# A change to a kernel

A Trainium2 kernel in raw Bass. Each change is traced through the code before it is run; then its result is given, and at the end why.

## The inputs

From the reference program:

~~~python
D_MODEL = 1024
BATCH = 1
SEQ = 512
DEPTH = 2
MLA_HEADS = 4
MLA_Q_LORA = 256
MLA_KV_LORA = 128
MLA_D_NOPE = 128
MLA_D_ROPE = 64
MLA_D_V = 128
ROPE_THETA = 10000.0
DIFF_HEADS = 4
DIFF_D_QK = 64
DIFF_D_V = 2 * DIFF_D_QK
SSD_HEADS = 16
SSD_HEAD_DIM = 64
SSD_D_INNER = SSD_HEADS * SSD_HEAD_DIM
SSD_GROUPS = 4
SSD_STATE = 128
SSD_CONV = 4
SSD_CHUNK = 128
SSD_CONV_DIM = SSD_D_INNER + 2 * SSD_GROUPS * SSD_STATE
D_MIX = MLA_HEADS * MLA_D_V + DIFF_HEADS * DIFF_D_V + SSD_D_INNER
IN_SIZES = (MLA_Q_LORA, MLA_KV_LORA, MLA_D_ROPE,
            DIFF_HEADS * 2 * DIFF_D_QK, DIFF_HEADS * 2 * DIFF_D_QK, DIFF_HEADS * DIFF_D_V,
            SSD_D_INNER, SSD_CONV_DIM, SSD_HEADS)
N_IN = sum(IN_SIZES)
MOE_GROUPS = 4
MOE_EXPERTS_PER_GROUP = 8
N_EXPERTS = MOE_GROUPS * MOE_EXPERTS_PER_GROUP
MOE_TOP_K = 2
D_EXPERT = 512
MOE_BLOCK = 128
Q_BLOCK = 128
NORM_EPS = 1e-6
SUBLN_EPS = 1e-5
kernel_name = 'hybrid_mla_diff_ssd_hmoe'
~~~

The reference program's inputs, by name, type and shape:

~~~text
x: float32 [1, 512, 1024]
c: float32 [1, 1024]
positions: int32 [1, 512]
w_ada: float32 [2, 1024, 6144]
b_ada: float32 [2, 6144]
norm1_w: float32 [2, 1024]
w_in: float32 [2, 1024, 5072]
mla_q_norm_w: float32 [2, 256]
mla_w_uq: float32 [2, 256, 768]
mla_kv_norm_w: float32 [2, 128]
mla_w_ukv: float32 [2, 128, 1024]
diff_lambda: float32 [2, 4, 64]
diff_subln_w: float32 [2, 128]
ssd_conv_w: float32 [2, 4, 2048]
ssd_conv_b: float32 [2, 2048]
ssd_dt_bias: float32 [2, 16]
ssd_a_log: float32 [2, 16]
ssd_d: float32 [2, 16]
ssd_norm_w: float32 [2, 1024]
w_out: float32 [2, 2048, 1024]
norm2_w: float32 [2, 1024]
router_w_group: float32 [2, 1024, 4]
router_b_group: float32 [2, 4]
router_w_expert: float32 [2, 1024, 32]
router_b_expert: float32 [2, 32]
exp_w_gate: float32 [2, 32, 1024, 512]
exp_w_up: float32 [2, 32, 1024, 512]
exp_w_down: float32 [2, 32, 512, 1024]
final_norm_w: float32 [1024]
~~~

## The kernel

This version passes the check below. Parts that the changes do not touch are left out, as marked.

~~~python
import math
from contextlib import ExitStack
import numpy as np
import concourse.bass as bass
from concourse import mybir
F32 = mybir.dt.float32
F32R = mybir.dt.float32r
BF16 = mybir.dt.bfloat16
I32 = mybir.dt.int32
U32 = mybir.dt.uint32
ALU = mybir.AluOpType
ACT = mybir.ActivationFunctionType
AX = mybir.AxisListType.X
P = 128
T, D, L = 512, 1024, 2
TT, KT = T // P, D // P
NH = 4
MQ, MKV, DN, DR, DV = 256, 128, 128, 64, 128
DQK = 64
SH, SP_, SG, SN_, SC = 16, 64, 4, 128, 4
DI = SH * SP_
NG, NE_G = 4, 8
NE = NG * NE_G
FE = 512
O_CQ, O_CKV, O_KPE, O_DQ, O_DK, O_DV, O_Z, O_XBC, O_DT = 0, 256, 384, 448, 960, 1472, 1984, 3008, 5056
N_IN = 5072
EPS, SUBEPS = 1e-6, 1e-5
NEG = -1.0e30
MLA_SCALE = (DN + DR) ** -0.5
DIFF_SCALE = DQK ** -0.5
SLOPES = [2.0 ** (-8.0 / NH * (h + 1)) for h in range(NH)]
NB_MAX = 42
PAIRS_MAX = 20
CH = 512
CHE = KT * CH
C_ID, C_U, C_SU, C_ONE, C_CM = 0, 128, 256, 384, 512
C_D4, C_D32, C_E32, C_K8, C_INV, C_PH, C_HALF = 1024, 1028, 1060, 1092, 1100, 1101, 1102
C_N = 1104 + 2
B_DTB, B_ALOG, B_D, B_RB, B_LAM, B_LI = 0, 16, 32, 48, 84, 340
B_N = 342
R_CW, R_CB, R_QN, R_KN, R_SUB, R_N = 0, 64, 80, 82, 83, 84
def shape_constants():
# ... lines 43 to 54 left out
    c[:, C_INV] = np.tile(inv, 4)
# ... lines 56 to 65 left out
    eids = np.tile(np.arange(48, dtype=np.int32)[None, :] % 32, (1, 1))
    return {"k_const": c, "k_pay": pay.reshape(P, -1), "k_table": table.reshape(P, -1), "k_lam": lam, "k_eid": eids}
def numbered(names):
    return {n: k for k, n in enumerate(names)}
SSD_FILL = [(n, m) for n in ("DQ", "DK", "DV") for m in range(4)]
DIFF_FILL = {2 * k: n for k, n in enumerate([("C", m) for m in range(4)] + [("A", j) for j in range(4, 9)])}
MLA_FILL = {4 + 4 * k: ("A", 9 + k) for k in range(3)}
def head_ends(u):
    return u >= 6 and (u - 6) % 4 == 0
ACC = numbered(
# ... lines 76 to 81 left out
TRN = numbered(["P"] + [("H", t, q) for t in range(TT) for q in range(2)] + [("T", m) for m in range(12)] + ["AT"]
               + [("Y", c, q) for c in range(TT) for q in range(2)])
CHUNKS = [("A", j) for j in range(4)] + [("I", j) for j in range(10)] + [("A", j) for j in range(4, 9)] + ["U"] + [("A", j) for j in range(9, 12)] \
    + [("O", j) for j in range(4)]
CHN = numbered(CHUNKS)
NCH = len(CHUNKS)
CHUNK_DMAS = {("I", 9): 3, "U": 7}
IN_COLS = [O_XBC, O_XBC + 512, O_XBC + 1024, O_XBC + 1536, O_Z, O_Z + 512, O_DQ, O_DK, O_DV, O_CQ]
def slot_count(n):
    return sum(16 * CHUNK_DMAS.get(CHUNKS[m], 1) for m in range(n % 2, n + 1, 2))
UNITS = 12
def unit_matrix(v):
    return (v // 2 + 2) % 6, v % 2, ("in", "out")[v >= 8]
SLOT_BASE = [slot_count(NCH - 1 if (NCH - 1) % 2 == s else NCH - 2) for s in range(2)] + [0] * 4
def hybrid_kernel(nc, x, c, positions, w_ada, b_ada, norm1_w, w_in, mla_q_norm_w, mla_w_uq, mla_kv_norm_w, mla_w_ukv,
# ... lines 97 to 100 left out
    with ExitStack() as ctx:
        at = {}
        def sb(name, shape, dt=F32):
            at[name] = (nc.sbuf_base + 31) // 32 * 32
            return ctx.enter_context(nc.sbuf_tensor(name, shape, dt))
        def sem(name):
            s = ctx.enter_context(nc.semaphore(name))
            layer_sems.append(s)
            return s
        def kept_sem(name):
            return ctx.enter_context(nc.semaphore(name))
        layer_sems = []
        RING = sb("ring", [P, 2, CHE])
        OV = sb("ov", [P, 4 * CHE])
        X = sb("x_sb", [P, TT, D])
        HT = sb("ht", [P, KT, T])
        MOD = sb("mod", [P, 6, D])
        YA = sb("ya", [P, 2, NH, T])
        F = sb("f_area", [P, 6144])
        TRIG = sb("trig", [P, T])
        CON = sb("con", [P, C_N])
        IDB = sb("ident_bf", [P, P], BF16)
        CMB = sb("causal_bf", [P, P], BF16)
        BC = sb("bc", [P, B_N])
        COLS = sb("cols", [P, R_N])
        COND = sb("cond", [P, KT])
        SM = sb("small", [P, 832])
        WDT = sb("w_dt", [P, KT, SH])
        WR = sb("w_router", [P, KT, NG + NE])
        PAY = sb("pay", [P, TT, 2, 4], I32)
        TBL = sb("tbl", [P, NB_MAX, 4], I32)
        EID = sb("eid", [1, 48], I32)
        ROWI = sb("row_idx", [P, 8], U32)
        GIDX = [sb(f"gidx{s}", [P, 1], U32) for s in range(2)]
        SIDX = [sb(f"sidx{s}", [P, 4], U32) for s in range(2)]
        SLOT = [RING[:, 0, :], RING[:, 1, :]] + [OV[:, j * CHE:(j + 1) * CHE] for j in range(4)]
        def ov(at, *shape):
            n = int(np.prod(shape))
            v = OV[:, at:at + n]
            return v if len(shape) == 1 else v.rearrange("p (a b) -> p a b", a=shape[0])
        def fa(at, *shape):
            n = int(np.prod(shape))
            v = F[:, at:at + n]
            return v if len(shape) == 1 else v.rearrange("p (a b) -> p a b", a=shape[0])
        XS, Z, BTOK, BT, CT = ov(0, TT, DI), ov(4096, TT, DI), ov(8192, TT, T), ov(10240, SG, T), ov(12288, SG, T)
        CV = [ov(14336, T), ov(14848, T)]
        SX = [ov(15360, T), ov(15872, T)]
        ST, XW, XD = fa(0, DI), fa(1024, DI), fa(2048, DI)
        MT = [fa(3072, 4, P), fa(3584, 4, P)]
        DQT, DKT = YA[:, 1], ov(14336, NH, T)
        DVT = YA[:, 0]
        CQT, CKVT, KPE, QN, QP, KN, VT = ov(0, 2, T), ov(1024, T), ov(1536, T), ov(2048, NH, T), ov(4096, NH, T), \
            ov(6144, NH, T), ov(8192, TT, T)
        PB = [ov(10240 + 512 * j, T) for j in range(4)]
        PT = ov(12288, TT, T)
        YT1, YT2, JSS = fa(4096, 512), fa(4608, 512), fa(5120, 256)
        ROT = fa(3072, T)
        DIST = fa(0, TT, T)
        SQB, RSB = fa(2048, T), fa(2560, T)
        POSR = fa(5632, T)
# ... lines 161 to 165 left out
        def rounded(name, region, first, *shape):
            return nc.alloc_sbuf_tensor_at(name, [P, *shape], F32R, offset=at[region] + 4 * first)
        def at_slot(j):
            return ("ring", j * CHE) if j < 2 else ("ov", (j - 2) * CHE)
        W_L = [rounded(f"w_low{j}", *at_slot(j), CHE) for j in range(6)]
        W_H = [rounded(f"w_high{k}", *(("f_area", 2048 * k) if k < 3 else ("mod", 0)), 2048) for k in range(4)]
        yaf = YA[:, :, :, :].rearrange("p a h t -> p (a h t)")
        htf = HT[:, :, :].rearrange("p k t -> p (k t)")
        XG, YB = [MOD[:, 2], MOD[:, 3]], [htf[:, 3072:4096], MOD[:, 4]]
        GS, HH = htf[:, 2048:2560], htf[:, 2560:3072]
        XG_H, XG_L = ([rounded(f"x_{part}{s}", "ya", 2048 * s + 1024 * k, KT, P) for s in range(2)]
                      for k, part in enumerate(("high", "low")))
        HH_H, HH_L = ([rounded(f"h_{part}{s}", "ht", 1024 * s + 512 * k, 4, P) for s in range(2)]
                      for k, part in enumerate(("high", "low")))
        CB = [yaf[:, 0:2048], yaf[:, 2048:4096], htf[:, 0:2048], htf[:, 2048:4096]]
        ID, UU, SU, ONE = (CON[:, a:a + P] for a in (C_ID, C_U, C_SU, C_ONE))
        def sm(at, *shape):
            n = int(np.prod(shape))
            v = SM[:, at:at + n]
            if len(shape) == 2:
                v = v.rearrange("p (a b) -> p a b", a=shape[0])
            return v
        SS, MS, RS = sm(0, TT), sm(4, TT), sm(8, TT)
        DTT, ADT, ACS, NACS, EACS, DEND, ETOT, STMP = (sm(16 + 64 * k, TT, SH) for k in range(8))
        ANEG = sm(528, SH)
        MX, NB_, SE, RR = sm(544, 4), sm(548, 4), sm(552, 4), sm(556, 4)
        LAM, LT, SUBW = sm(560, 1), sm(561, 2), sm(563, 1)
        SSG, MSG, RSG = (sm(768 + 16 * k, TT, SG) for k in range(3))
        POSQ = sm(816, TT)
        ACST = F[0:TT * SH, 5376:5504]
        LPR = F[:, 5120:5248]
        ROWS = F[0:R_N, 5504:5632]
        CROW = F[0:KT, 4096:4224]
        RM, RV, RP_, RW, R1, R2, R3, R4 = (sm(576 + 4 * k, TT) for k in range(8))
        GL, GE, PEN = sm(608, TT, NG), sm(624, TT, NG), sm(640, TT, NG)
        EL, LM, OH1, OH2, MM, POS, BLK, TMPE, ROWF = (YA[:, 1, k // 4, 128 * (k % 4):128 * (k % 4) + 128]
                                                      .rearrange("p (t e) -> p t e", t=TT) for k in range(9))
        OVS, OVE = (YA[:, 1, 3, 32 * k:32 * k + 32] for k in range(2))
        OVR = YA[0:32, 1, 3, 128:256]
        OVT = YA[0:32, 1, 3, 256:260]
        NPF = YA[0:1, 1, 3, 264:280]
        KCMP = YA[0:1, 1, 2, 256:512].rearrange("p (k e) -> p k e", k=8)
        PS = [ctx.enter_context(nc.psum_tensor(f"bank{b}", [P, 512], F32)) for b in range(8)]
# ... lines 209 to 220 left out
        s_pch = sem("s_pch")
# ... lines 222 to 281 left out
        s_xt = sem("s_xt")
# ... lines 283 to 288 left out
        s_hh = sem("s_hh")
# ... lines 290 to 292 left out
        s_ye = sem("s_ye")
        s_slot = [sem("s_slot0"), sem("s_slot1")]
        s_all = sem("s_all")
        s_cmb = [sem(f"s_cmb{t}") for t in range(TT)]
        s_gd = [kept_sem("s_gd0"), kept_sem("s_gd1")]
        s_sd = [kept_sem("s_sd0"), kept_sem("s_sd1")]
# ... lines 299 to 317 left out
        N_PAR = 16 * 16
        def acc_bank(name):
            n = ACC[name]
            return PS[n % 2], s_accf[n % 2], n // 2 + 1
        def tr_bank(name):
            n = TRN[name]
            return PS[2 + n % 2], s_trf[n % 2], n // 2 + 1
        def evacuated(eng, name):
            _, free, k = acc_bank(name)
            eng.wait_ge(free, k)
        def turned_out(eng, name):
            _, free, k = tr_bank(name)
            eng.wait_ge(free, k)
        def flat(v):
            return v.rearrange("p a b -> p (a b)")
        def last_group(n):
            name = CHUNKS[n]
            if name == "U":
                return s_acc, ACC[("V", 3)] + 1
            if name[0] == "A":
                return s_acc, ACC[name] + 1
            if name[0] == "O":
                return (s_oc, name[1] + 1) if name[1] < 3 else (s_o, TT)
            j = name[1]
            tile = (("X", 4 * j + 3) if j < 4 else ("Z", 4 * j - 13) if j < 6 else
                    (("DQ", "DK", "DV")[j - 6], 3) if j < 9 else ("C", 3))
            return s_acc, ACC[tile] + 1
        def tiles4(bank):
            return bank[:, :].rearrange("p (k j) -> p k j", k=4)
        def unit_of(buf, v, half=None):
            if half is None:
                return buf[:, :].rearrange("p (k n) -> p k n", k=4)
            if v % UNITS < 8:
                return buf[:, half * 2048:(half + 1) * 2048].rearrange("p (k n) -> p k n", k=4)
            return buf[:, :].rearrange("p (k n) -> p k n", k=4)[:, :, half * CH:(half + 1) * CH]
        def down_bank(v):
            return PS[(5, 6, 7, 5)[v - 8]]
        def more_pairs(eng):
            eng.wait_ge(s_eid, 1)
            return eng.value_load(EID[0:1, 41:42], min_val=15, max_val=PAIRS_MAX - 1)
        def pairs(eng):
            eng.wait_ge(s_eid, 1)
            return eng.value_load(EID[0:1, 40:41], min_val=16, max_val=PAIRS_MAX)
        @block.sync
        def _(sp):
# ... lines 363 to 369 left out
            with sp.Fori(0, L) as l:
                def rows(w, o, n):
                    return w[bass.ds(l, 1), :, o:o + n].rearrange("a (k p) n -> p (a k) n", p=P)
                def load_chunk(n):
                    name, dst, landed = CHUNKS[n], SLOT[n % 2], s_load[n % 2]
# ... lines 375 to 384 left out
                    elif name == "U":
                        uq = dst[:, 0:2048].rearrange("p (k h n) -> p k h n", k=2, h=NH)
                        for k in range(2):
                            src = mla_w_uq[bass.ds(l, 1), k * P:(k + 1) * P, :].rearrange("a p (h n) -> (a p) h n", h=NH)
                            for a, b, o in ((0, 192, 0), (192, 224, 160), (224, 256, 128)):
                                sp.dma_start(uq[:, k, :, a:b], src[:, :, o:o + b - a]).then_inc(landed, 16)
                        sp.dma_start(dst[:, 2048:3072],
                                     mla_w_ukv[bass.ds(l, 1)].rearrange("a p n -> (a p) n")).then_inc(landed, 16)
                    else:
                        j = name[1]
                        sp.dma_start(dst.rearrange("p (f n) -> p f n", f=4),
                                     w_out[bass.ds(l, 1), j * 512:(j + 1) * 512, :]
                                     .rearrange("a (f p) n -> p (a f) n", p=P)).then_inc(landed, 16)
                small = [(NW1, norm1_w[bass.ds(l, 1)].partition_broadcast(P)),
                         (ROWS[R_CW:R_CW + 64, :], ssd_conv_w[bass.ds(l, 1)].rearrange("a k (m p) -> (a k m) p", p=P)),
                         (ROWS[R_CB:R_CB + 16, :], ssd_conv_b[bass.ds(l, 1)].rearrange("a (m p) -> (a m) p", p=P)),
                         (ROWS[R_QN:R_QN + 2, :], mla_q_norm_w[bass.ds(l, 1)].rearrange("a (m p) -> (a m) p", p=P)),
                         (ROWS[R_KN:R_KN + 1, :], mla_kv_norm_w[bass.ds(l, 1)]),
                         (ROWS[R_SUB:R_SUB + 1, :], diff_subln_w[bass.ds(l, 1)]),
                         (BC[:, B_LAM:B_LAM + 256], diff_lambda[bass.ds(l, 1)].rearrange("a k d -> a (k d)").partition_broadcast(P)),
                         (WDT[:, :, :], rows(w_in, O_DT, SH)),
                         (WR[:, :, 0:NG], rows(router_w_group, 0, NG)),
                         (WR[:, :, NG:], rows(router_w_expert, 0, NE))]
                for at, n, w in ((B_DTB, SH, ssd_dt_bias), (B_ALOG, SH, ssd_a_log), (B_D, SH, ssd_d),
                                 (B_RB, NG, router_b_group), (B_RB + NG, NE, router_b_expert), (B_LI, 2, k_lam)):
                    small.append((BC[:, at:at + n], w[bass.ds(l, 1)].partition_broadcast(P)))
                assert 16 * len(small) == N_PAR
                load_chunk(0)
                for dst, src in small:
                    sp.dma_start(dst, src).then_inc(s_par, 16)
                def load_bias(a, b):
                    sp.dma_start(MOD[:, a:b, :].rearrange("p a n -> p (a n)"),
                                 b_ada[bass.ds(l, 1), a * D:b * D].partition_broadcast(P)).then_inc(s_bada, 16)
                load_bias(0, 2)
                for n in range(1, 4):
# ... lines 420 to 422 left out
                sp.dma_start(POSR.bitcast(I32), positions.partition_broadcast(P)).then_inc(s_pos, 16)
                sp.dma_start(TBL[:, :, :].rearrange("p k w -> p (k w)"), k_table).then_inc(s_tblini, 16)
                sp.wait_ge(s_tblini, 16)
                sp.dma_start(slot_table.rearrange("(p k) w -> p (k w)", p=P),
                             TBL[:, :, :].rearrange("p k w -> p (k w)")).then_inc(s_tblini, 16)
                for n in range(4, 8):
                    load_chunk(n)
                sp.wait_ge(s_n1done, 1)
                sp.dma_start(NW2, norm2_w[bass.ds(l, 1)].partition_broadcast(P)).then_inc(s_late, 16)
                sp.dma_start(SNW, ssd_norm_w[bass.ds(l, 1)].partition_broadcast(P)).then_inc(s_late, 16)
                for n in range(8, NCH):
                    load_chunk(n)
                def load_expert(m, e):
                    slot, kind = (m + 2) % 6, (0, 1, 0, 1, 2, 2)[m]
                    w = (exp_w_gate, exp_w_up, exp_w_down)[kind][bass.ds(l, 1), bass.ds(e, 1)]
                    sp.dma_start(SLOT[slot].rearrange("p (k n) -> p k n", k=4 if kind == 2 else KT),
                                 w.rearrange("a b (k p) n -> p (a b k) n", p=P)).then_inc(s_load[slot], 16)
# ... lines 440 to 449 left out
                for q in s_disp:
                    sp.wait_ge(q, 16)
                sp.dma_start(TBL[:, :, :].rearrange("p k w -> p (k w)"),
                             slot_table.rearrange("(p k) w -> p (k w)", p=P)).then_inc(s_tbl, 16)
                more = more_pairs(sp)
                with sp.Fori(0, more) as i:
                    e = [sp.value_load(EID[0:1, bass.ds(i * 2 + (2 + s), 1)], min_val=0, max_val=NE - 1) for s in range(2)]
                    for m in range(6):
                        s = (0, 0, 1, 1, 0, 1)[m]
# ... lines 459 to 461 left out
                for t in range(TT):
                    sp.dma_start(CB[t], expert_rows[t * 2 * P:(t + 1) * 2 * P, :].rearrange("(p s) d -> p (s d)", s=2)).then_inc(s_cmb[t], 16)
                sp.sem_inc(s_end, 1)
                sp.wait_ge(s_end, l * 5 + 5)
# ... lines 466 to 475 left out
        def _(pool):
            pool.wait_ge(s_con, 80)
            half = CON[:, C_HALF:C_HALF + 1]
            def rstd(dst, src, n, done):
                pool.tensor_tensor(dst, src, half.broadcast_to([P, n]), ALU.pow).then_inc(done, 1)
            with pool.Fori(0, L) as l:
                pool.wait_ge(s_ms, 1)
                rstd(RS, MS, TT, s_rs)
                for cc in range(TT):
                    pool.wait_ge(s_msg, cc + 1)
                    rstd(RSG[:, cc, :], MSG[:, cc, :], SG, s_rsg)
                for t in range(TT):
                    pool.wait_ge(s_ms, t + 2)
                    rstd(RS[:, t:t + 1], MS[:, t:t + 1], 1, s_rs)
                pool.wait_ge(s_tblini, 32)
                pool.wait_ge(s_row, 1)
                for t in range(TT):
                    for s in range(2):
                        k = 2 * t + s
                        pool.indirect_dma_start(slot_table, bass.IndirectOffsetOnAxis(ap=ROWI[:, k:k + 1], axis=0), PAY[:, t, s, :], None,
                                                bounds_check=P * NB_MAX - 1, oob_is_err=False).then_inc(s_disp[k], 16)
                for s in range(2):
                    pool.memset(XG[s], 0.0).then_inc(s_pch, 1)
                pool.wait_ge(s_pch, 2)
                pool.wait_ge(s_tbl, 16)
                pool.wait_ge(s_h2st, 16 * TT)
                def gather(s):
                    pool.indirect_dma_start(XG[s], None, h2_rows, bass.IndirectOffsetOnAxis(ap=GIDX[s][:, 0:1], axis=0),
                                            bounds_check=T - 1, oob_is_err=False).then_inc(s_gd[s], 16)
                for s in range(2):
                    pool.tensor_copy(GIDX[s][:, :], TBL[:, s, 0:1].bitcast(U32)).then_inc(s_pch, 1)
                    pool.tensor_copy(SIDX[s][:, 0:3], TBL[:, s, 0:3].bitcast(U32)).then_inc(s_slot[s], 1)
                for s in range(2):
                    pool.wait_ge(s_pch, 3 + s)
                    gather(s)
                n_pairs = pairs(pool)
                def after(q, value):
                    pool.wait_ge(q, value)
                    pool.sem_inc(s_tick, 1)
                with pool.Fori(0, n_pairs) as i:
                    for s in range(2):
                        after(s_xt, i * 2 + (s + 1))
                        pool.tensor_copy(GIDX[s][:, :], TBL[:, bass.ds(i * 2 + (2 + s), 1), 0:1]
                                         .rearrange("p a b -> p (a b)").bitcast(U32)).then_inc(s_pch, 1)
                        after(s_pch, i * 2 + (5 + s))
                        gather(s)
                        after(s_ye, i * 4 + (2 * s + 3))
                        pool.indirect_dma_start(expert_rows, bass.IndirectOffsetOnAxis(ap=SIDX[s][:, 1:2], axis=0), YB[s], None,
                                                bounds_check=2 * T - 1, oob_is_err=False).then_inc(s_sd[s], 16)
                        after(s_sd[s], i * 16 + 16)
                        pool.tensor_copy(SIDX[s][:, 0:3], TBL[:, bass.ds(i * 2 + (2 + s), 1), 0:3]
                                         .rearrange("p a b -> p (a b)").bitcast(U32)).then_inc(s_slot[s], 1)
                for s in range(2):
                    after(s_gd[s], n_pairs * 16 + 16)
                pool.sem_inc(s_all, 1)
                for q in (*s_gd, *s_sd, *s_disp):
                    pool.dma_reset(range(q.num, q.num + 1))
                    pool.sem_clear(q)
                pool.sem_inc(s_end, 1)
                after(s_clr, l + 1)
            pool.wait_ge(s_fin, 1)
            rstd(RS, MS, TT, s_finr)
        @block.scalar
        def _(act):
            act.wait_ge(s_pro, 1)
            act.activation(COND[:, :], PS[2][:, 0:KT], ACT.Silu).then_inc(s_proa, 1)
            act.wait_ge(s_prod, 1)
            act.activation(TRIG[:, :], TRIG[:, :], ACT.Sin).then_inc(s_proa, 1)
            with act.Fori(0, L) as l:
                chain = [0]
                def link(ins):
                    chain[0] += 1
                    ins.then_inc(s_ach, 1)
                    act.wait_ge(s_ach, chain[0])
                def acc_ready(name):
                    act.wait_ge(s_acc, ACC[name] + 1)
                    return acc_bank(name)
                def tr_ready(name):
                    act.wait_ge(s_tr, TRN[name] + 1)
                    return tr_bank(name)
                act.wait_ge(s_x0, 16)
# ... lines 557 to 591 left out
                def squares(cc, hf):
                    act.wait_ge(s_yn, 2 * cc + hf + 1)
                    for q in range(2):
                        g = 2 * hf + q
                        link(act.activation(JSS, Z[:, cc, 256 * g:256 * g + 256], ACT.Square, accum_out=SSG[:, cc, g:g + 1]))
                    act.sem_inc(s_ssg, 1)
                def fill_out(k):
                    name, m = SSD_FILL[k]
                    bank, free, _ = acc_ready((name, m))
                    act.activation({"DQ": DQT, "DK": DKT, "DV": DVT}[name][:, m, :], bank[:, :], ACT.Copy).then_inc(free, 1)
# ... lines 602 to 621 left out
                def exps(base, u, width, scale):
                    for m in range(width):
                        b, n = (width * u + m) % 4, (u % 4 + 1) * P
                        act.wait_ge(s_nb, base + width * u + m + 1)
                        link(act.activation(PB[b][:, 0:n], PB[b][:, 0:n], ACT.Exp, bias=NB_[:, b:b + 1], scale=scale,
                                            accum_out=SE[:, b:b + 1]))
                        act.sem_inc(s_ex, 1)
                def turned(k):
                    i = k % 4
                    act.wait_ge(s_tp, k + 1)
                    if i == 0 and k >= 4:
                        act.wait_ge(s_pv, k // 4)
                    act.activation(PT[:, 0:i + 1, i * P:(i + 1) * P],
                                   PS[6][:, 0:(i + 1) * P].rearrange("p (j q) -> p j q", j=i + 1), ACT.Copy).then_inc(s_pt, 1)
                def rms_rows(name, n, eps, done):
                    bank, free, k = acc_ready(name)
                    act.activation(RSB, bank[:, :], ACT.Ln, scale=1.0 / n, bias=eps).then_inc(free, 1)
                    act.wait_ge(free, k)
                    act.activation(RSB, RSB, ACT.Exp, scale=-0.5).then_inc(done, 1)
# ... lines 641 to 675 left out
                def feature_major2(t):
                    act.wait_ge(s_nt, t + 1)
                    for q in range(2):
                        ins = act.activation(H2T[:, 4 * q:4 * q + 4, t * P:(t + 1) * P],
                                             PS[2 * t + q][:, :].rearrange("p (k t) -> p k t", k=4), ACT.Copy)
                    ins.then_inc(s_ntf, 1)
# ... lines 682 to 693 left out
                def high(i, v):
                    slot, half, kind = unit_matrix(v % UNITS)
                    if half == 0:
                        act.wait_ge(s_load[slot], i * 16 + (SLOT_BASE[slot] + 16 * (1 + v // UNITS)))
                    if v >= 4:
                        act.wait_ge(s_unit, i * UNITS + (v - 3))
                    act.activation(unit_of(W_H[v % 4], v), unit_of(SLOT[slot], v, half), ACT.Copy).then_inc(s_hi, 1)
                def rows_high(s, count):
                    act.wait_ge(s_xt, count)
                    act.activation(XG_H[s][:, 0:4, :], tiles4(PS[0]), ACT.Copy)
                    act.activation(XG_H[s][:, 4:8, :], tiles4(PS[1]), ACT.Copy).then_inc(s_xh, 1)
                def hidden_high(s, count):
                    act.wait_ge(s_htp, count)
                    act.activation(HH_H[s][:, :, :], tiles4(PS[4]), ACT.Copy).then_inc(s_hth, 1)
                def gate(i, s):
                    act.wait_ge(s_unit, i * UNITS + (4 * s + 2))
                    act.activation(GS, PS[2][:, :], ACT.Silu).then_inc(s_gs, 1)
                def pair(i, ahead):
                    high(i, 4)
                    gate(i, 0)
                    rows_high(1, i * 2 + 2)
                    for v in (5, 6, 7, 8):
                        high(i, v)
                    hidden_high(0, i * 2 + 1)
                    gate(i, 1)
                    for v in (9, 10, 11):
                        high(i, v)
                    hidden_high(1, i * 2 + 2)
                    if ahead:
                        high(i, 12)
                        rows_high(0, i * 2 + 3)
                        for v in (13, 14, 15):
                            high(i, v)
# ... lines 727 to 742 left out
        def _(dve):
            own = [0]
            def olink(ins):
                own[0] += 1
                ins.then_inc(s_prov, 1)
                dve.wait_ge(s_prov, own[0])
# ... lines 749 to 769 left out
            with dve.Fori(0, L) as l:
                chain = [0]
                def link(ins):
                    chain[0] += 1
                    ins.then_inc(s_dch, 1)
                    dve.wait_ge(s_dch, chain[0])
                def signal(ins, q, n=1):
                    link(ins)
                    dve.sem_inc(q, n)
                def acc_ready(name):
                    dve.wait_ge(s_acc, ACC[name] + 1)
                    return acc_bank(name)
                dve.wait_ge(s_ss1, 1)
                signal(dve.tensor_scalar(MS, SS, 1.0 / D, EPS, ALU.mult, ALU.add), s_ms)
                def ada_row(j):
                    bank, free, _ = acc_ready(("A", j))
                    row = MOD[:, j // 2, (j % 2) * CH:(j % 2 + 1) * CH]
                    signal(dve.tensor_tensor(row, bank[:, :], row, ALU.add), free)
# ... lines 788 to 816 left out
                def per_chunk(v):
                    return v.rearrange("p (a h) -> p a h", a=1).broadcast_to([P, TT, SH])
# ... lines 819 to 839 left out
                def heads(v, n=SH):
                    return v.rearrange("p (h d) -> p h d", h=n)
                def each(v, n):
                    return v.rearrange("p (h a) -> p h a", a=1).broadcast_to([P, n, SP_])
                def norm_chunk(cc):
                    dve.wait_ge(s_ssg, 2 * cc + 2)
                    signal(dve.tensor_scalar(MSG[:, cc, :], SSG[:, cc, :], 1.0 / 256, EPS, ALU.mult, ALU.add), s_msg)
                    dve.wait_ge(s_rsg, cc + 1)
                    for g in range(SG):
                        zg = Z[:, cc, 256 * g:256 * g + 256]
                        ins = dve.scalar_tensor_tensor(zg, zg, RSG[:, cc, g:g + 1], SNW[:, 256 * g:256 * g + 256], ALU.mult, ALU.mult)
                    signal(ins, s_ynn)
# ... lines 852 to 890 left out
                for i in range(TT):
# ... lines 892 to 894 left out
                    link(dve.tensor_tensor(DIST[:, i, 0:n], DIST[:, i, 0:n], CON[:, C_CM + 512 - n:C_CM + 512], ALU.subtract))
                def maxima(b, n, scale, count):
                    link(dve.tensor_reduce(MX[:, b:b + 1], PB[b][:, 0:n], AX, ALU.max))
                    signal(dve.tensor_scalar(NB_[:, b:b + 1], MX[:, b:b + 1], -scale, None, ALU.mult), s_nb)
                def diff_scores(u):
                    h, i = u // 4, u % 4
                    n = (i + 1) * P
                    if u >= 2:
                        dve.wait_ge(s_tp, u - 1)
                    for m in range(2):
                        b = (2 * u + m) % 4
                        dve.wait_ge(s_sc, 2 * u + m + 1)
                        signal(dve.scalar_tensor_tensor(PB[b][:, 0:n], DIST[:, i, 0:n], -SLOPES[h] / DIFF_SCALE, PS[2 + b][:, 0:n],
                                                        ALU.mult, ALU.add), s_scf)
                        maxima(b, n, DIFF_SCALE, 2 * u + m)
                def diff_probs(u):
                    i, b = u % 4, 2 * (u % 2)
                    n = (i + 1) * P
                    dve.wait_ge(s_ex, 2 * u + 2)
                    link(dve.reciprocal(RR[:, b:b + 2], SE[:, b:b + 2]))
                    link(dve.tensor_tensor(RR[:, b + 1:b + 2], RR[:, b + 1:b + 2], LAM, ALU.mult))
                    link(dve.tensor_scalar(PB[b + 1][:, 0:n], PB[b + 1][:, 0:n], RR[:, b + 1:b + 2], None, ALU.mult))
                    signal(dve.scalar_tensor_tensor(PB[b][:, 0:n], PB[b][:, 0:n], RR[:, b:b + 1], PB[b + 1][:, 0:n], ALU.mult, ALU.subtract), s_at)
                def rotate(dst, bank, free, done):
                    link(dve.tensor_tensor(dst, bank[0:64, :], TRIG[0:64, :], ALU.mult))
                    signal(dve.tensor_tensor(ROT[0:64, :], bank[64:128, :], TRIG[64:128, :], ALU.mult), free)
                    signal(dve.tensor_tensor(dst, dst, ROT[0:64, :], ALU.add), done)
                def filled(name):
                    kind, m = name
                    if kind == "A":
                        ada_row(m)
                        return
                    bank, free, _ = acc_ready(name)
                    if m == 3:
                        rotate(KPE[0:64, :], bank, free, s_kpe)
                    else:
                        signal(dve.tensor_copy(CQT[:, m, :] if m < 2 else CKVT, bank[:, :]), free)
# ... lines 932 to 952 left out
                def mla_scores(u):
                    b, n = u % 4, (u % 4 + 1) * P
                    if u >= 4:
                        dve.wait_ge(s_tp, 16 + u - 3)
                    dve.wait_ge(s_sc, 32 + u + 1)
                    signal(dve.tensor_tensor(PB[b][:, 0:n], PS[2 + b][:, 0:n], CON[:, C_CM + 512 - n:C_CM + 512], ALU.add), s_scf)
                    maxima(b, n, MLA_SCALE, 32 + u)
                def mla_probs(u):
                    b, n = u % 4, (u % 4 + 1) * P
                    dve.wait_ge(s_ex, 32 + u + 1)
                    link(dve.reciprocal(RR[:, b:b + 1], SE[:, b:b + 1]))
                    signal(dve.tensor_scalar(PB[b][:, 0:n], PB[b][:, 0:n], RR[:, b:b + 1], None, ALU.mult), s_at)
                for u in range(19):
                    if u >= 6 and (u - 6) % 4 == 0:
# ... lines 967 to 976 left out
                def residual(t):
                    if t >= 2:
                        dve.wait_ge(s_nt, t - 1)
                        dve.wait_ge(s_h2st, 16 * (t - 1))
                    dve.wait_ge(s_o, t + 1)
                    for q in range(2):
                        cols = slice(q * CH, (q + 1) * CH)
                        link(dve.tensor_tensor(H2R[t % 2][:, cols], PS[2 * t + q][:, :], MOD[:, 2, cols], ALU.mult))
                    signal(dve.tensor_tensor(X[:, t, :], X[:, t, :], H2R[t % 2], ALU.add), s_xr)
                def norm2(t):
                    dve.wait_ge(s_ss2, t + 1)
                    signal(dve.tensor_scalar(MS[:, t:t + 1], SS[:, t:t + 1], 1.0 / D, EPS, ALU.mult, ALU.add), s_ms)
                    dve.wait_ge(s_rs, t + 2)
                    link(dve.scalar_tensor_tensor(H2R[t % 2], X[:, t, :], RS[:, t:t + 1], MOD[:, 4], ALU.mult, ALU.mult))
                    signal(dve.tensor_tensor(H2R[t % 2], H2R[t % 2], MOD[:, 3], ALU.add), s_h2)
# ... lines 992 to 1000 left out
                def per_token(v, n):
                    return v.rearrange("p (t a) -> p t a", a=1).broadcast_to([P, TT, n])
                def per_entry(v, n):
                    return v.rearrange("p (a e) -> p a e", a=1).broadcast_to([P, TT, n])
                def first_of_max(oh, v, best, order, n):
                    link(dve.tensor_reduce(best, v, AX, ALU.max))
                    link(dve.tensor_tensor(oh, v, per_token(best, n), ALU.is_equal))
                    link(dve.tensor_tensor(oh, oh, per_entry(order, n), ALU.mult))
                    link(dve.tensor_reduce(RV, oh, AX, ALU.max))
                    link(dve.tensor_tensor(oh, oh, per_token(RV, n), ALU.is_equal))
# ... lines 1011 to 1023 left out
                link(dve.reciprocal(R3, R3))
                link(dve.tensor_scalar(R4, RW, 1.0, None, ALU.add))
                link(dve.reciprocal(R4, R4))
                link(dve.tensor_tensor(R3, R3, R4, ALU.mult))
                weight = PAY[:, :, :, :].bitcast(F32)
                link(dve.tensor_copy(weight[:, :, 0, 2], R3))
                link(dve.tensor_tensor(weight[:, :, 1, 2], R3, RW, ALU.mult))
                dve.wait_ge(s_pp, 1)
                cnt = PS[1][0:NE, 64:65]
                for k, limit in enumerate((P, 2 * P, 3 * P)):
                    link(dve.tensor_scalar(OVT[:, k:k + 1], cnt, float(limit), None, ALU.is_gt))
                link(dve.tensor_tensor(OVT[:, 0:1], OVT[:, 0:1], OVT[:, 1:2], ALU.add))
                link(dve.tensor_tensor(OVT[:, 0:1], OVT[:, 0:1], OVT[:, 2:3], ALU.add))
                signal(dve.tensor_scalar(OVR, ONE[0:NE, :], OVT[:, 0:1], None, ALU.mult), s_ovt)
                link(dve.tensor_copy(flat(POS), PS[0][:, 0:TT * NE]))
                link(dve.tensor_scalar(flat(BLK), flat(POS), float(P), None, ALU.is_ge))
                for limit in (2 * P, 3 * P):
                    link(dve.scalar_tensor_tensor(flat(BLK), flat(POS), float(limit), flat(BLK), ALU.is_ge, ALU.add))
# ... lines 1042 to 1048 left out
                link(dve.tensor_reduce(NPF[:, 0:8], KCMP, AX, ALU.add))
                link(dve.tensor_scalar(EID[0:1, 32:40], NPF[:, 0:8], float(NE - 1), None, ALU.min))
                over = PS[2][0:1, 128:129]
                link(dve.tensor_scalar(NPF[:, 8:9], over, 0.0, 16.0, ALU.is_gt, ALU.add))
                for limit in (2.0, 4.0, 6.0):
                    link(dve.scalar_tensor_tensor(NPF[:, 8:9], over, limit, NPF[:, 8:9], ALU.is_gt, ALU.add))
                link(dve.tensor_copy(EID[0:1, 40:41], NPF[:, 8:9]))
                signal(dve.tensor_scalar(EID[0:1, 41:42], NPF[:, 8:9], -1.0, None, ALU.add), s_eid)
                link(dve.tensor_tensor(TMPE, BLK, per_entry(OVS, NE), ALU.add))
                link(dve.tensor_scalar(flat(TMPE), flat(TMPE), float(NE - 1), None, ALU.add))
                e32 = per_entry(CON[:, C_E32:C_E32 + 32], NE)
                link(dve.tensor_tensor(TMPE, TMPE, e32, ALU.subtract))
                link(dve.scalar_tensor_tensor(flat(TMPE), flat(BLK), 0.0, flat(TMPE), ALU.is_gt, ALU.mult))
                link(dve.tensor_tensor(TMPE, TMPE, e32, ALU.add))
                link(dve.scalar_tensor_tensor(flat(ROWF), flat(ROWF), float(NB_MAX), flat(TMPE), ALU.mult, ALU.add))
                for s, oh in enumerate((OH1, OH2)):
                    link(dve.tensor_tensor(TMPE, oh, ROWF, ALU.mult))
                    link(dve.tensor_reduce(RV, TMPE, AX, ALU.add))
                    link(dve.tensor_copy(ROWI[:, s:8:2], RV))
                dve.sem_inc(s_row, 1)
                more = more_pairs(dve)
                dve.sem_inc(s_ye, 1)
                def low(i, v):
                    slot, half, kind = unit_matrix(v % UNITS)
                    dve.wait_ge(s_hi, i * UNITS + (v + 1))
                    dve.tensor_tensor(unit_of(W_L[slot], v, half), unit_of(SLOT[slot], v, half),
                                      unit_of(W_H[v % 4], v).bitcast(F32), ALU.subtract).then_inc(s_lo, 1)
                def rows_low(s, count):
                    dve.wait_ge(s_xh, count)
                    dve.tensor_tensor(XG_L[s][:, 0:4, :], tiles4(PS[0]), XG_H[s][:, 0:4, :].bitcast(F32), ALU.subtract)
                    dve.tensor_tensor(XG_L[s][:, 4:8, :], tiles4(PS[1]), XG_H[s][:, 4:8, :].bitcast(F32), ALU.subtract).then_inc(s_xl, 1)
                def hidden(i, s):
                    dve.wait_ge(s_slot[s], i + 1)
                    dve.wait_ge(s_gs, i * 2 + (s + 1))
                    dve.wait_ge(s_unit, i * UNITS + (4 * s + 4))
                    dve.scalar_tensor_tensor(HH, PS[3][:, :], SIDX[s][:, 2:3].bitcast(F32), GS, ALU.mult, ALU.mult).then_inc(s_hh, 1)
                def hidden_low(s, count):
                    dve.wait_ge(s_hth, count)
                    dve.tensor_tensor(HH_L[s][:, :, :], tiles4(PS[4]), HH_H[s][:, :, :].bitcast(F32), ALU.subtract).then_inc(s_htl, 1)
                def output_half(i, v):
                    s, q = divmod(v - 8, 2)
                    dve.wait_ge(s_unit, i * UNITS + (v + 1))
                    dve.tensor_copy(YB[s][:, q * CH:(q + 1) * CH], down_bank(v)[:, :]).then_inc(s_ye, 1)
                def pair(i, ahead):
                    low(i, 4)
                    rows_low(1, i * 2 + 2)
                    low(i, 5)
                    low(i, 6)
                    hidden(i, 0)
                    low(i, 7)
                    low(i, 8)
                    hidden_low(0, i * 2 + 1)
                    low(i, 9)
                    hidden(i, 1)
                    low(i, 10)
                    output_half(i, 8)
                    hidden_low(1, i * 2 + 2)
                    low(i, 11)
                    output_half(i, 9)
                    if ahead:
                        low(i, 12)
                        rows_low(0, i * 2 + 3)
                        low(i, 13)
                    output_half(i, 10)
                    if ahead:
                        low(i, 14)
                    output_half(i, 11)
                    if ahead:
                        low(i, 15)
                for v in range(4):
                    low(0, v)
                rows_low(0, 1)
                with dve.Fori(0, more) as i:
                    pair(i, True)
                pair(more, False)
                for t in range(TT):
                    dve.wait_ge(s_cmb[t], 16)
# ... lines 1126 to 1140 left out
        def _(pe):
# ... lines 1142 to 1144 left out
            ln = dict(start=True, stop=True)
            with pe.Fori(0, L) as l:
                def begin(name):
                    bank, free, k = acc_bank(name)
                    if k >= 2:
                        pe.wait_ge(free, k - 1)
                    return bank
                def begin_tr(name):
                    bank, free, k = tr_bank(name)
                    if k >= 2:
                        pe.wait_ge(free, k - 1)
                    return bank
                def chunk(name):
                    n = CHN[name]
                    pe.wait_ge(s_load[n % 2], slot_count(n))
                    return SLOT[n % 2]
                def tile_of(v, t):
                    return v[:, t * P:(t + 1) * P]
                def turn(bank, blocks, done):
                    for j, v in enumerate(blocks):
                        ins = pe.transpose(bank[:, j * P:(j + 1) * P], v, ID)
                    ins.then_inc(done, 1)
                def ada(j):
                    w = chunk(("A", j)).rearrange("p (k n) -> p k n", k=KT)
                    bank = begin(("A", j))
                    for k in range(KT):
                        ins = pe.matmul(bank[:, :], COND[:, k:k + 1].broadcast_to([P, P]), w[:, k, :], start=(k == 0), stop=(k == KT - 1))
                    ins.then_inc(s_acc, 1)
                def project(name, lhs, rhs):
                    bank = begin(name)
                    n = len(lhs)
                    for k in range(n):
                        ins = pe.matmul(bank[:, :], lhs[k], rhs[k], start=(k == 0), stop=(k == n - 1))
                    ins.then_inc(s_acc, 1)
                def in_feature(name, j, m):
                    w = chunk(("I", j)).rearrange("p (k n) -> p k n", k=KT)
                    project(name, [tile_of(w[:, k, :], m) for k in range(KT)], [HT[:, k, :] for k in range(KT)])
                def in_token(name, j, t):
                    w = chunk(("I", j)).rearrange("p (k n) -> p k n", k=KT)
                    project(name, [tile_of(HT[:, k, :], t) for k in range(KT)], [w[:, k, :] for k in range(KT)])
# ... lines 1185 to 1195 left out
                def token_major(m):
                    bank = begin_tr(("T", m))
                    pe.wait_ge(s_sx, m + 1)
                    src = SX[m % 2] if m < 8 else BT[:, m - 8, :]
                    turn(bank, [tile_of(src, t) for t in range(TT)], s_tr)
# ... lines 1201 to 1220 left out
                def decay_rows(cc, g):
                    bank = begin(("R", cc, g))
                    pe.matmul(bank[:, :], IDB[:, :], CMB[:, :].rearrange("p (a l) -> p a l", a=1).broadcast_to([P, 4, P]), start=True, stop=False)
                    for h in range(4):
                        j = cc * SH + 4 * g + h
                        ins = pe.matmul(tile_of(bank, h), ID[0:TT * SH, j:j + 1].broadcast_to([TT * SH, P]), ACST,
                                        start=False, stop=(h == 3))
                    ins.then_inc(s_acc, 1)
                def ssd_group(cc, g):
# ... lines 1230 to 1252 left out
                def fill(name):
                    kind, m = name
                    if kind == "A":
                        ada(m)
                    elif kind == "DV":
                        in_token(name, 8, m)
                    else:
                        in_feature(name, {"DQ": 6, "DK": 7, "C": 9}[kind], m)
# ... lines 1261 to 1276 left out
                def transposed(k, buf):
                    pe.wait_ge(s_at, k + 1)
                    if k:
                        pe.wait_ge(s_pt, k)
                    turn(PS[6], [tile_of(buf, j) for j in range(k % 4 + 1)], s_tp)
                def values(h, v):
                    pe.wait_ge(s_pt, 4 * h + 4)
                    if h:
                        pe.wait_ge(s_ya, h)
                    for j in range(TT):
                        ins = pe.matmul(PS[7][:, j * P:T], v[j], PT[:, j, j * P:T], start=(j == 0), stop=(j == TT - 1))
                    ins.then_inc(s_pv, 1)
                def diff_scores(u):
                    h, i = u // 4, u % 4
                    for m in range(2):
                        k = 2 * u + m
                        b, rows = k % 4, slice(64 * m, 64 * m + 64)
                        if k >= 4:
                            pe.wait_ge(s_scf, k - 3)
                        pe.matmul(PS[2 + b][:, 0:(i + 1) * P], DQT[rows, h, i * P:(i + 1) * P], DKT[rows, h, 0:(i + 1) * P], **ln).then_inc(s_sc, 1)
# ... lines 1297 to 1317 left out
                pe.matmul(bank[:, :], ONE, SQB, start=True, stop=False)
                pe.matmul(bank[:, :], ONE, PB[0], start=False, stop=True).then_inc(s_acc, 1)
                bank = begin("SK")
                pe.wait_ge(s_csq, 3)
# ... lines 1322 to 1341 left out
                def mla_scores(u):
                    h, i, b = u // 4, u % 4, u % 4
                    if u >= 4:
                        pe.wait_ge(s_scf, 32 + u - 3)
                    out_, n = PS[2 + b], (i + 1) * P
                    pe.matmul(out_[:, 0:n], tile_of(QN[:, h, :], i), KN[:, h, 0:n], start=True, stop=False)
                    pe.matmul(out_[:, 0:n], tile_of(QP[0:64, h, :], i), KPE[0:64, 0:n], start=False, stop=True).then_inc(s_sc, 1)
                turned_out(pe, ("Y", 3, 0))
                turned_out(pe, ("Y", 3, 1))
# ... lines 1351 to 1381 left out
                def logits(t):
                    pe.wait_ge(s_ntf, t + 1)
                    for k in range(KT):
                        ins = pe.matmul(PS[2 * t][:, 0:NG + NE], tile_of(H2T[:, k, :], t), WR[:, k, :], start=(k == 0), stop=(k == KT - 1))
                    ins.then_inc(s_lg, 1)
# ... lines 1387 to 1408 left out
                def turn_rows(i, s):
                    pe.wait_ge(s_gd[s], i * 16 + 16)
                    for q in range(2):
                        for k in range(4):
                            ins = pe.transpose(tile_of(PS[q], k), tile_of(XG[s], 4 * q + k), ID)
                    ins.then_inc(s_xt, 1)
                def unit(i, v):
                    slot, half, kind = unit_matrix(v)
# ... lines 1417 to 1429 left out
                def turn_hidden(i, s):
                    pe.wait_ge(s_hh, i * 2 + (s + 1))
                    for k in range(4):
                        ins = pe.transpose(tile_of(PS[4], k), tile_of(HH, k), ID)
                    ins.then_inc(s_htp, 1)
                def pair(i, ahead):
                    pe.wait_ge(s_xl, i * 2 + 1)
                    unit(i, 0)
                    unit(i, 1)
                    turn_rows(i, 1)
                    unit(i, 2)
                    unit(i, 3)
                    pe.wait_ge(s_xl, i * 2 + 2)
                    pe.wait_ge(s_gs, i * 2 + 1)
                    unit(i, 4)
                    unit(i, 5)
                    turn_hidden(i, 0)
                    unit(i, 6)
                    unit(i, 7)
                    pe.wait_ge(s_htl, i * 2 + 1)
                    pe.wait_ge(s_ye, i * 4 + 1)
                    unit(i, 8)
                    turn_hidden(i, 1)
                    unit(i, 9)
                    if ahead:
                        turn_rows(i + 1, 0)
                    pe.wait_ge(s_htl, i * 2 + 2)
                    unit(i, 10)
                    pe.wait_ge(s_ye, i * 4 + 2)
                    unit(i, 11)
                turn_rows(0, 0)
# ... lines 1461 to 1466 left out
INS = ["x", "c", "positions", "w_ada", "b_ada", "norm1_w", "w_in", "mla_q_norm_w", "mla_w_uq", "mla_kv_norm_w", "mla_w_ukv",
# ... lines 1468 to 1470 left out
def kernel(**inputs):
# ... lines 1472 to 1476 left out
    args = [nc.dram_tensor(n, a.shape, mybir.dt.from_np(a.dtype), kind="ExternalInput").ap() for n, a in arrays.items()]
    out = nc.dram_tensor("out", (1, T, D), F32, kind="ExternalOutput").ap()
    h2_rows = nc.dram_tensor("h2_rows", (T, D), F32, kind="Internal").ap()
    expert_rows = nc.dram_tensor("expert_rows", (2 * T, D), F32, kind="Internal").ap()
    slot_table = nc.dram_tensor("slot_table", (P * NB_MAX, 4), I32, kind="Internal").ap()
# ... lines 1482 to 1485 left out
~~~

## The check

Each version is built for the chip and then run in the instruction-level simulator with its race detector on. The run must end, and the outputs must be finite and agree with the reference within bounds. A version can fail by a data race, a semaphore race, a deadlock, NaN or inf, wrong values, a read of memory that it has not written, or a refusal by the build. The simulator fills memory that was never written with NaN and refuses most reads of bytes that still belong to an earlier tile.

## Change 1, to the kernel above

~~~diff
--- before.py
+++ after.py
@@ -508,25 +508,40 @@
                 for s in range(2):
                     pool.wait_ge(s_pch, 3 + s)
                     gather(s)
-                n_pairs = pairs(pool)
+                more = more_pairs(pool)
                 def after(q, value):
                     pool.wait_ge(q, value)
                     pool.sem_inc(s_tick, 1)
-                with pool.Fori(0, n_pairs) as i:
+                def gather_next(s, col, count):
+                    pool.tensor_copy(GIDX[s][:, :], TBL[:, bass.ds(col, 1), 0:1].rearrange("p a b -> p (a b)").bitcast(U32)).then_inc(s_pch, 1)
+                    after(s_pch, count + 1)
+                    gather(s)
+                def scatter(i, s):
+                    after(s_ye, i * 4 + (2 * s + 3))
+                    pool.indirect_dma_start(expert_rows, bass.IndirectOffsetOnAxis(ap=SIDX[s][:, 1:2], axis=0), YB[s], None,
+                                            bounds_check=2 * T - 1, oob_is_err=False).then_inc(s_sd[s], 16)
+                for s in range(2):
+                    pool.wait_ge(s_xt, s + 1)
+                    pool.tensor_copy(GIDX[s][:, :], TBL[:, 2 + s, 0:1].bitcast(U32)).then_inc(s_pch, 1)
+                    pool.wait_ge(s_pch, 5 + s)
+                    gather(s)
+                with pool.Fori(0, more) as i:
+                    after(s_xt, i * 2 + 3)
+                    gather_next(0, i * 2 + 4, i * 2 + 6)
+                    scatter(i, 0)
+                    scatter(i, 1)
+                    after(s_xt, i * 2 + 4)
+                    gather_next(1, i * 2 + 5, i * 2 + 7)
                     for s in range(2):
-                        after(s_xt, i * 2 + (s + 1))
-                        pool.tensor_copy(GIDX[s][:, :], TBL[:, bass.ds(i * 2 + (2 + s), 1), 0:1]
-                                         .rearrange("p a b -> p (a b)").bitcast(U32)).then_inc(s_pch, 1)
-                        after(s_pch, i * 2 + (5 + s))
-                        gather(s)
-                        after(s_ye, i * 4 + (2 * s + 3))
-                        pool.indirect_dma_start(expert_rows, bass.IndirectOffsetOnAxis(ap=SIDX[s][:, 1:2], axis=0), YB[s], None,
-                                                bounds_check=2 * T - 1, oob_is_err=False).then_inc(s_sd[s], 16)
                         after(s_sd[s], i * 16 + 16)
                         pool.tensor_copy(SIDX[s][:, 0:3], TBL[:, bass.ds(i * 2 + (2 + s), 1), 0:3]
                                          .rearrange("p a b -> p (a b)").bitcast(U32)).then_inc(s_slot[s], 1)
                 for s in range(2):
-                    after(s_gd[s], n_pairs * 16 + 16)
+                    after(s_slot[s], more + 1)
+                    scatter(more, s)
+                for s in range(2):
+                    after(s_sd[s], more * 16 + 16)
+                    after(s_gd[s], more * 16 + 32)
                 pool.sem_inc(s_all, 1)
                 for q in (*s_gd, *s_sd, *s_disp):
                     pool.dma_reset(range(q.num, q.num + 1))
@@ -1078,15 +1093,17 @@
                     dve.tensor_tensor(XG_L[s][:, 0:4, :], tiles4(PS[0]), XG_H[s][:, 0:4, :].bitcast(F32), ALU.subtract)
                     dve.tensor_tensor(XG_L[s][:, 4:8, :], tiles4(PS[1]), XG_H[s][:, 4:8, :].bitcast(F32), ALU.subtract).then_inc(s_xl, 1)
                 def hidden(i, s):
-                    dve.wait_ge(s_slot[s], i + 1)
                     dve.wait_ge(s_gs, i * 2 + (s + 1))
                     dve.wait_ge(s_unit, i * UNITS + (4 * s + 4))
-                    dve.scalar_tensor_tensor(HH, PS[3][:, :], SIDX[s][:, 2:3].bitcast(F32), GS, ALU.mult, ALU.mult).then_inc(s_hh, 1)
+                    weight = TBL[:, bass.ds(i * 2 + s, 1), 2:3].rearrange("p a b -> p (a b)").bitcast(F32)
+                    dve.scalar_tensor_tensor(HH, PS[3][:, :], weight, GS, ALU.mult, ALU.mult).then_inc(s_hh, 1)
                 def hidden_low(s, count):
                     dve.wait_ge(s_hth, count)
                     dve.tensor_tensor(HH_L[s][:, :, :], tiles4(PS[4]), HH_H[s][:, :, :].bitcast(F32), ALU.subtract).then_inc(s_htl, 1)
                 def output_half(i, v):
                     s, q = divmod(v - 8, 2)
+                    if q == 0:
+                        dve.wait_ge(s_slot[s], i + 1)
                     dve.wait_ge(s_unit, i * UNITS + (v + 1))
                     dve.tensor_copy(YB[s][:, q * CH:(q + 1) * CH], down_bank(v)[:, :]).then_inc(s_ye, 1)
                 def pair(i, ahead):
~~~

### Trace

1. The diff by hunk.
   - Pool, hunk 1: `pairs(pool)` becomes `more_pairs(pool)`, which reads EID column 41. Two prologue gathers are added from TBL columns 2 and 3. The loop shrinks to `more` trips, with its gathers one pair further ahead, and both scatters are issued before either `s_sd` wait. A tail scatters pair `more`. Touched: EID, GIDX, SIDX, XG, YB, TBL, h2_rows, expert_rows, `s_eid`, `s_xt`, `s_pch`, `s_gd`, `s_ye`, `s_sd`, `s_slot`, `s_tick`.
   - DVE, hunk 2: `hidden` loses its `s_slot` wait and takes its scalar from TBL column `i * 2 + s`. `output_half` gains the `s_slot` wait when q is 0.

2. EID. `more_pairs` waits `s_eid` ≥ 1. DVE signals `s_eid` on the write of `EID[0:1, 41:42]`, the very cell Pool now loads. Its value is n−1, between 15 and 19.

3. `s_xt` against the gathers. PE calls turn_rows(0,0), then in pair 0 turn_rows(0,1) and turn_rows(1,0), then in pair 1 turn_rows(1,1). Rows (i,s) therefore give value 2i+s+1. The prologue waits for 1 and 2, so XG[s] has been read for pair 0 before it is overwritten. Loop trip 0 waits for 3, rows (1,0), then loads column 4; later it waits for 4, rows (1,1), and loads column 5. Each gather is for pair i+2 and overwrites rows already turned. GIDX[s] is rewritten only after the same wait. Turn_rows had waited `s_gd[s]` ≥ i*16+16, so the preceding gather, including its read of the indices, had ended. One gather per semaphore is in flight.

4. `s_pch`. Two memsets give 2 and the first copies 3 and 4. The prologue copies give 5 and 6, matching `5 + s`. In trip i the calls wait for 2i+7 and 2i+8; trip 0 brings 7 and 8. Trip 7 starts at 20 and reaches 21 and 22, which is 2·7+7 and 2·7+8. The counts agree.

5. Last trip and bounds. With more = 19, i = 18 loads columns 40 and 41 of 42. The old loop's last trip, i = 19, used columns 40 and 41 too. Total gathers per s are 1+1+more = more+2, and the final wait is `more * 16 + 32`, which is 16(more+2). Scatters per s are more+1, matching `more * 16 + 16`. `s_slot` ends at 1+more, which the tail awaits.

6. Could Pool and PE block each other? Trip i first needs rows (i+1,0), which PE turns after unit 9 of pair i. For i = 0 that needs `s_gd[0]` ≥ 32, supplied by the prologue. Unit 8 needs `s_ye` ≥ 4i+1, the outputs of the pair before. DVE's output_half(i,8) now needs `s_slot[0]` ≥ i+1, that is, the end of Pool trip i−1. That trip needs `s_ye` ≥ 4i+1 (already given by output_half(i−1,11)) and `s_xt` ≥ 2i+2, rows (i,1).

7. PE turns rows (i,1) after unit 1 of pair i, with `s_gd[1]` ≥ 16i+16. For i = 1 this is 32, the prologue; for i = 2 it is 48, trip 0's second gather, which waited only for rows (1,1). DVE's work before output_half(i,8) contains rows_low(1), which also follows rows (i,1), and no unmet wait on Pool. The chain runs backwards in time at every link, so no cycle appears. Part of `unit` and of SP's load loop is left out.

8. `s_ye` counts. DVE's initial increment gives 1; halves 8 to 11 of pair i give 4i+2 to 4i+5. Scatter (i,0) waits 4i+3 and (i,1) waits 4i+5. For i = more the tail's waits are satisfied by `pair(more, False)`.

9. YB reuse, now that `hidden` does not wait. YB[s] is written only in `output_half`, and its q = 0 call waits `s_slot[s]` ≥ i+1. Pool raises that only after `after(s_sd[s], ...)` of scatter i−1. The q = 1 half follows on the same queue. The protection moved with the write.

10. SIDX. Does Pool read its own copy without a wait in the loop? Scatter (i,s) waits for `s_ye` 4i+2s+3, and DVE reached that only past `s_slot[s]` ≥ i+1, which the copy increments. The order is carried through DVE; the tail waits directly. The copy overwrites SIDX only after `s_sd[s]`, and DVE no longer reads SIDX.

11. Two scatters in flight on expert_rows. The old code awaited `s_sd[0]` before issuing s = 1; now both can be in flight. The Trainium skill, on DMA, says two DMAs through the same engine are not ordered unless the second is issued after a wait on the first's completion semaphore, and that a row repeated within one scatter keeps one writer. Across the two, each row is one (token, choice) destination from different table columns, with `bounds_check=2 * T - 1` dropping others. The padding values sit in left-out lines of `shape_constants`, but an in-range padding row would already collide inside one scatter. The eight dispatch scatters into slot_table likewise go out without waits between them, each on its own semaphore. No overlapping row follows.

12. TBL read by DVE. The writer is SP's DMA counted by `s_tbl`. Pool waits `s_tbl` ≥ 16, then gathers; PE waits `s_gd`, turns rows, and its units raise `s_unit`, which `hidden` awaits. So the load precedes the read through that chain. The next layer's k_table write comes after `s_end` ≥ l*5+5. The column is right: SIDX for pair i came from column 2i+s, field 2, which is `i * 2 + s`, `2:3`. Its maximum is 39.

13. Operand form. The view is [P,1], 4 bytes, starting at partition 0, bitcast to F32; one input is in PSUM and GS in SBUF. The Trainium skill on VectorE allows a [P,1] per-partition scalar. Its address now depends on the loop register, where the old one was fixed; the Trainium skill does not say whether a scalar operand may have such an address. No printed line refuses it.

14. Removed waits and clearing. Before `sem_clear`, Pool has waited `s_xt` 2·more+2, so PE's last `s_gd` wait has passed, and both `s_sd` and `s_gd` are complete. `s_all` rises after the last scatter lands, so SP's expert_rows reads, if gated by it in the left-out lines, stay safe. `s_tick` changes from 8n+3 to 8n+1 per layer, and no printed line waits on it.

15. Weighing: counts, buffers and column indices agree on the first, middle and last trips. The riskiest new access is DVE's register-addressed scalar from TBL, whose data is ordered by `pool.wait_ge(s_tbl, 16)` through `s_gd` and `s_unit`. The remaining doubt is the builder's view of that operand, then the two concurrent scatters. The forecast is a pass.

Verdict before the run: it passes the check (chance of passing: 80 in 100).

### Result

The version passed the check.

## Why change 1 passed

A near version deadlocked:

~~~text
DeadlockException: Deadlock detected!
simulate(): machine quiescent with 25 timeline(s) still parked — deadlock:
  core 0 I-1656: parked on SemWait { wait: SyncWait { sync_type: semaphore, id: 180, ant_name: Some("s_xt"), wait_mode: sem_ge_reg, wait_value: None, wait_reg: Some("Activation_tmp_1653") }, receive_overhead_ns: 8 }
  core 0 I-3549: parked on SemWait { wait: SyncWait { sync_type: semaphore, id: 181, ant_name: Some("s_xh"), wait_mode: sem_ge_reg, wait_value: None, wait_reg: Some("DVE_tmp_3546") }, receive_overhead_ns: 7 }
[cut]
~~~

From that version to this one:

~~~diff
--- before.py
+++ after.py
@@ -521,15 +521,16 @@
                     pool.indirect_dma_start(expert_rows, bass.IndirectOffsetOnAxis(ap=SIDX[s][:, 1:2], axis=0), YB[s], None,
                                             bounds_check=2 * T - 1, oob_is_err=False).then_inc(s_sd[s], 16)
-                pool.wait_ge(s_xt, 2)
-                pool.tensor_copy(GIDX[1][:, :], TBL[:, 3, 0:1].bitcast(U32)).then_inc(s_pch, 1)
-                pool.wait_ge(s_pch, 5)
-                gather(1)
+                for s in range(2):
+                    pool.wait_ge(s_xt, s + 1)
+                    pool.tensor_copy(GIDX[s][:, :], TBL[:, 2 + s, 0:1].bitcast(U32)).then_inc(s_pch, 1)
+                    pool.wait_ge(s_pch, 5 + s)
+                    gather(s)
                 with pool.Fori(0, more) as i:
                     after(s_xt, i * 2 + 3)
-                    gather_next(0, i * 2 + 4, i * 2 + 5)
+                    gather_next(0, i * 2 + 4, i * 2 + 6)
                     scatter(i, 0)
                     scatter(i, 1)
                     after(s_xt, i * 2 + 4)
-                    gather_next(1, i * 2 + 5, i * 2 + 6)
+                    gather_next(1, i * 2 + 5, i * 2 + 7)
                     for s in range(2):
                         after(s_sd[s], i * 16 + 16)
@@ -541,5 +542,5 @@
                 for s in range(2):
                     after(s_sd[s], more * 16 + 16)
-                    after(s_gd[s], more * 16 + 16 * (s + 1))
+                    after(s_gd[s], more * 16 + 32)
                 pool.sem_inc(s_all, 1)
                 for q in (*s_gd, *s_sd, *s_disp):
~~~

Pool now runs its gathers one pair further ahead, so the easy break is the start. In trip 0 Pool stops at `after(s_xt, i * 2 + 3)`, that is 3. The third increment of `s_xt` comes from `turn_rows(1, 0)`, which first waits `pe.wait_ge(s_gd[s], i * 16 + 16)`: 32 on `s_gd[0]`. The first gathers give only 16, so the second gather for s = 0 must be issued before the loop. `for s in range(2):` with `TBL[:, 2 + s, 0:1]` issues it, gated by `s_xt` ≥ 1.

The near version gathered only for s = 1 there. `s_gd[0]` stayed at 16, PE could not turn rows (1,0), and Pool waited for that very turn. Its message shows the effect downstream: an Activation wait on `s_xt`, likely `rows_high(0, i*2+3)`, and a DVE wait on `s_xh`, likely `rows_low(0, i * 2 + 3)`. The Pool and PE waits are not in the printed part.

The remaining counts follow: `s_pch` thresholds rise by one, and both `s_gd` end at `more * 16 + 32`, being more + 2 gathers each. The near version's final wait asked `s_gd[0]` for only `more * 16 + 16`. The rule comes from the code's own semaphore counts. The simulator pass settles nothing about the chip, which was not run.

The trace in hindsight. The forecast was right. Step 6 decided it: rows (1,0) need `s_gd[0]` ≥ 32, "supplied by the prologue"; steps 4 and 5 confirm the counts (7 and 8 in trip 0, more + 2 gathers). One clause is false: step 7 says trip 0's second gather "waited only for rows (1,1)", but on Pool's queue it also stands behind the `s_ye` waits of `scatter(i, 0)` and `scatter(i, 1)`, 3 and 5 in trip 0. DVE's output halves of pair 0 meet both, so the finding of no cycle holds. Steps 6 and 12 lean on `unit`, partly left out, and step 11's padding rows rest on an inference about left-out lines of `shape_constants`. The result settles step 13's doubt for the builder and simulator: the register-addressed [P,1] scalar is accepted. It also shows no race reported for the two concurrent scatters of step 11 on these inputs.

To carry over. When a prefetch loop is moved one trip further ahead, count for each buffer the prologue's issues against the first wait of the consumer whose signal the loop itself awaits, then recheck the final drain count.
